# A change to a kernel

A Trainium2 kernel in Tile for eight cores. Each change is traced through the code before it is run; then its result is given, and at the end why.

## The inputs

From the reference program:

~~~python
D_MODEL = 1024
BATCH = 1
SEQ = 512
DEPTH = 1
CHUNK = 64
N_META = 16
HEAD_DIM = 64
N_Q_HEADS = 8
N_KV_HEADS = 2
Q_PER_KV = N_Q_HEADS // N_KV_HEADS
ATTN_WIDTH = N_Q_HEADS * HEAD_DIM
KV_WIDTH = N_KV_HEADS * HEAD_DIM
WINDOW = 128
WINDOW_CHUNKS = WINDOW // CHUNK
LRU_WIDTH = D_MODEL // 2
LRU_BLOCKS = 8
LRU_BLOCK = LRU_WIDTH // LRU_BLOCKS
CONV_WIDTH = 4
LRU_C = 8.0
MIX_WIDTH = ATTN_WIDTH + LRU_WIDTH
IN_WIDTH = ATTN_WIDTH + 2 * KV_WIDTH + 2 * LRU_WIDTH
D_FF = 2816
EPS = 1e-6
ATTN_SCALE = HEAD_DIM ** -0.5
NEG_INF = -1e30
kernel_name = "hymba_rglru_swa_sink_macaron"
_drawn_inputs = setup_float32
def setup_float32(seed: int = 0) -> dict:
    key = jax.random.key(0)
    ks = jax.random.split(key, 26)
    f32 = jnp.float32
    def nrm(k, shape, scale):
        return jax.random.normal(k, shape, f32) * scale
    def gain(k, shape):
        return 1.0 + 0.05 * jax.random.normal(k, shape, f32)
    a0 = jax.random.uniform(ks[14], (DEPTH, LRU_WIDTH), f32, minval=0.9, maxval=0.999)
    sig = a0 ** (1.0 / LRU_C)
    lru_lambda = jnp.log(sig) - jnp.log1p(-sig)
    return {
        "x": nrm(ks[0], (BATCH, SEQ, D_MODEL), 1.0),
        "meta_tokens": nrm(ks[1], (N_META, D_MODEL), 1.0),
        "ffn1_norm": gain(ks[2], (DEPTH, D_MODEL)),
        "ffn1_w_gate": nrm(ks[3], (DEPTH, D_MODEL, D_FF), D_MODEL ** -0.5),
        "ffn1_w_up": nrm(ks[4], (DEPTH, D_MODEL, D_FF), D_MODEL ** -0.5),
        "ffn1_w_down": nrm(ks[5], (DEPTH, D_FF, D_MODEL), D_FF ** -0.5),
        "mix_norm": gain(ks[6], (DEPTH, D_MODEL)),
        "w_in": nrm(ks[7], (DEPTH, D_MODEL, IN_WIDTH), D_MODEL ** -0.5),
        "attn_sinks": nrm(ks[8], (DEPTH, N_Q_HEADS), 1.0),
        "conv_w": nrm(ks[9], (DEPTH, CONV_WIDTH, LRU_WIDTH), CONV_WIDTH ** -0.5),
        "conv_b": nrm(ks[10], (DEPTH, LRU_WIDTH), 0.02),
        "lru_wa": nrm(ks[11], (DEPTH, LRU_BLOCKS, LRU_BLOCK, LRU_BLOCK), LRU_BLOCK ** -0.5),
        "lru_ba": nrm(ks[12], (DEPTH, LRU_BLOCKS, LRU_BLOCK), 0.02),
        "lru_wx": nrm(ks[13], (DEPTH, LRU_BLOCKS, LRU_BLOCK, LRU_BLOCK), LRU_BLOCK ** -0.5),
        "lru_bx": nrm(ks[15], (DEPTH, LRU_BLOCKS, LRU_BLOCK), 0.02),
        "lru_lambda": lru_lambda,
        "attn_out_norm": gain(ks[16], (DEPTH, ATTN_WIDTH)),
        "lru_out_norm": gain(ks[17], (DEPTH, LRU_WIDTH)),
        "w_out": nrm(ks[18], (DEPTH, MIX_WIDTH, D_MODEL), MIX_WIDTH ** -0.5),
        "ffn2_norm": gain(ks[19], (DEPTH, D_MODEL)),
        "ffn2_w_gate": nrm(ks[20], (DEPTH, D_MODEL, D_FF), D_MODEL ** -0.5),
        "ffn2_w_up": nrm(ks[21], (DEPTH, D_MODEL, D_FF), D_MODEL ** -0.5),
        "ffn2_w_down": nrm(ks[22], (DEPTH, D_FF, D_MODEL), D_FF ** -0.5),
        "final_norm": gain(ks[23], (D_MODEL,)),
    }
def setup_float32(seed=0):
    import zlib
    import numpy as np
    out = dict(_drawn_inputs(seed))
    spreads = {}
    factors = {'attn_sinks': 8.0, 'lru_ba': 8.0, 'lru_bx': 8.0, 'ffn2_norm': 3.917}
    for name, (base, spread) in spreads.items():
        noise = np.random.default_rng([zlib.crc32(name.encode()), seed]).standard_normal(out[name].shape)
        drawn = base * np.exp(spread * noise) if base else spread * noise
        out[name] = __import__('jax').numpy.asarray(drawn.astype(out[name].dtype))
    for name, factor in factors.items():
        out[name] = (out[name] * factor).astype(out[name].dtype)
    return out
def setup_inputs():
    return {k: jnp.asarray(v).astype(jnp.bfloat16) for k, v in setup_float32(0).items()}
~~~

## The kernel

This version passes the check below. Parts that the changes do not touch are left out, as marked.

~~~python
import math
from concourse import mybir
import concourse.bass as bass
from concourse.libnrt import PhysicalAddress
from concourse.masks import make_identity
from concourse.kernels.custom_comms.operand import DstId, remote_transfer
from concourse.replica_groups import get_dma_mask_from_physical, logical_to_physical_core_id
BF = mybir.dt.bfloat16
F = mybir.dt.float32
A = mybir.AluOpType
AF = mybir.ActivationFunctionType
AX = mybir.AxisListType
G8 = [list(range(8))]
EPS = 1e-6
FS = (128, 128, 96)
HW = (272, 256)
LN_EXP = "natural_log_exp_and_others"
def input_shard_spec():
    C = ("core_a", "core_b", "hbm")
    return {
        "ffn1_w_gate": (None, None, C),
        "ffn1_w_up": (None, None, C),
        "ffn1_w_down": (None, C, None),
        "ffn2_w_gate": (None, None, C),
        "ffn2_w_up": (None, None, C),
        "ffn2_w_down": (None, C, None),
    }
def kernel(tc, ins, outs):
    nc = tc.nc
    out = outs[0]
    V, S, P, T, Q = nc.vector, nc.scalar, nc.gpsimd, nc.tensor, nc.sync
    x, meta = ins["x"], ins["meta_tokens"]
    with tc.sbuf_pool(name="sb", bufs=1) as sb, \
# ... lines 34 to 36 left out
        with tc.manual_schedule():
            def bank(name, dt=F, n=512):
                return pp.tile([128, n], dt, name=name, tag="b")
            def dep(a, b, why="order"):
                tc.add_manual_dep(a.ins, b.ins.name, mybir.DependencyInfo(mybir.DependencyClass.Sync, mybir.DependencyReason.DATA), reason=why)
            bigs = []
            def big(out_, in_, after=None):
                i = Q.dma_start(out=out_, in_=in_)
                if len(bigs) >= 3:
                    dep(i, bigs[-3])
                if after is not None:
                    dep(i, after)
                bigs.append(i)
                return i
            S.preload_act_table(AF.Silu)
            zer = sb.tile([128, 180], BF, name="zer")
            V.memset(zer[:], 0.0)
            ones = sb.tile([128, 128], BF, name="ones")
            V.memset(ones[:], 1.0)
            hA_ = ph.tile([128, 512], F, name="hA", tag="hA")
            hB_ = ph.tile([128, 512], F, name="hB", tag="hB")
            hT = [t[:, 0:332].rearrange("p (c r) -> p c r", c=4) for t in (hA_, hB_)]
            def hcol(c):
                return hT[c // 4][:, c % 4, :]
            def warm2(n):
                t = bank("wm")
                for _ in range(n):
                    T.matmul(t[:, 0:180], ones[:], zer[:], start=True, stop=True)
            def warm(n, fresh=False, after=None):
                for k in range(n):
                    m = T.matmul(hA_[:, 332:512], ones[:], zer[:], start=fresh, stop=fresh, skip_group_check=True)
                    if after is not None and k == 0:
                        dep(m, after)
            xn = [sb.tile([128, 2, 1024], BF, name=f"xn{i}", tag=f"u{i}") for i in range(2)]
            xb = {3: xn[0][:, 0, :], 2: xn[0][:, 1, :], 1: xn[1][:, 0, :], 0: xn[1][:, 1, :]}
            xv = x[0, :, :].rearrange("(s b t) d -> b s t d", s=8, b=4)
            mn = sb.tile([16, 1024], BF, name="mn")
            par = sb.tile([52, 128], BF, name="par")
            wg1 = sb.tile([128, 8, 352], BF, name="wg1", tag="wg")
            wu1 = sb.tile([128, 8, 352], BF, name="wu1", tag="wu")
            wd1 = sb.tile([128, 3, 1024], BF, name="wd1", tag="wd1")
# ... lines 78 to 89 left out
            ident = sb.tile([128, 128], BF, name="ident")
            make_identity(nc, ident[:])
            epst = sb.tile([128, 1], F, name="epst")
            V.memset(epst[:], EPS)
            ssx = sb.tile([128, 5], F, name="ssx")
            V.memset(ssx[:], 0.0)
            nhalf = sb.tile([128, 5], F, name="nhalf")
            V.memset(nhalf[:], -0.5)
            tiny = sb.tile([128, 1], F, name="tiny")
            V.memset(tiny[:], 1.0 + 1.2e-7)
            den = sb.tile([128, 4], F, name="den")
            ssf = sb.tile([128, 4], F, name="ssf")
            sel16 = sb.tile([128, 16], BF, name="sel16")
            self_ = sb.tile([128, 16], F, name="self_")
            V.tensor_reduce(out=self_[:], in_=ident[:].rearrange("p (r m) -> p m r", r=8), axis=AX.X, op=A.add)
            V.tensor_scalar(out=sel16[:], in0=self_[:], scalar1=0.5, scalar2=None, op0=A.mult)
            selB = sb.tile([128, 2, 32], BF, name="selB")
# ... lines 107 to 109 left out
            gsel = sb.tile([128, 4, 32], F, name="gsel")
            gself = sb.tile([128, 32], F, name="gself")
            V.tensor_reduce(out=gself[:], in_=ident[:].rearrange("p (q m) -> p m q", q=4), axis=AX.X, op=A.add)
            V.tensor_copy(out=gsel[:], in_=gself[:].unsqueeze(1).to_broadcast([128, 4, 32]))
            id2 = sb.tile([128, 64], BF, name="id2")
            V.tensor_tensor(out=id2[:], in0=ident[:, 0:64], in1=ident[:, 64:128], op=A.add)
            sel3 = sb.tile([24, 3], BF, name="sel3")
            sel3f = sb.tile([24, 3], F, name="sel3f")
            V.tensor_reduce(out=sel3f[:], in_=ident[0:24, 0:24].rearrange("p (r m) -> p m r", r=8), axis=AX.X, op=A.add)
            V.tensor_scalar(out=sel3[:], in0=sel3f[:], scalar1=0.5, scalar2=None, op0=A.mult)
            ind = sb.tile([4, 332], BF, name="ind")
            V.tensor_copy(out=ind[:].rearrange("p (b r) -> p b r", b=4), in_=ident[0:4, 0:4].unsqueeze(2).to_broadcast([4, 4, 83]))
            V.memset(den[:], 0.0)
            mtab = sb.tile([128, 8], BF, name="mtab")
            V.memset(mtab[:], 0.0)
            V.memset(mtab[:, 0:1], -1e30 / 128)
            mrow = sb.tile([128, 128], BF, name="mrow")
# ... lines 127 to 129 left out
            xl = sb.tile([120, 1024], BF, name="xl")
            P.memset(xl[64:96, :], 0.0)
            qb = sb.tile([128, 4, 128], BF, name="qb")
            P.memset(qb[:], 0.0)
            oA = [sb.tile([128, 1024], BF, name=f"oA{i}") for i in range(4)]
            xt = sb.tile([128, 4, 86], BF, name="xt")
            P.memset(xt[:, :, 0:3], 0.0)
            b0 = sb.tile([128, 4, 64], F, name="b0")
            P.memset(b0[:], 0.0)
            d0 = sb.tile([128, 4, 9], F, name="d0")
# ... lines 140 to 147 left out
            rx = sb.tile([128, 5], F, name="rx")
            xnT = sb.tile([128, 8, 528], BF, name="xnT")
            g1 = sb.tile([128, 8], F, name="g1")
            def sumsq(col, src, n, eng):
                junk = wk.tile([128, 1024], BF, name="junk", bufs=2)
                if eng is S:
                    S.activation(out=junk[0:n], in_=src, func=AF.Square, accum_out=ssx[0:n, col:col + 1])
                else:
                    V.scalar_tensor_tensor(out=junk[0:n], in0=src, scalar=1.0, in1=src, op0=A.mult, op1=A.mult,
                                           accum_out=ssx[0:n, col:col + 1])
            def rstd(c0, c1):
                P.tensor_scalar(out=rx[:, c0:c1], in0=ssx[:, c0:c1], scalar1=1.0 / 1024, scalar2=EPS, op0=A.mult, op1=A.add)
                P.tensor_tensor(out=rx[:, c0:c1], in0=rx[:, c0:c1], in1=nhalf[:, c0:c1], op=A.pow)
            rbc = sb.tile([128, 528], F, name="rbc")
            def diag(col, n):
                dg = wk.tile([128, 128], BF, name="dg", bufs=5)
                V.tensor_scalar(out=dg[0:n, 0:n], in0=ident[0:n, 0:n], scalar1=rx[0:n, col:col + 1], scalar2=None, op0=A.mult)
                return dg
            def bcast(c0, c1, dgs):
                t = bank("rbc")
                for n, (a0, m, dg) in enumerate(dgs):
                    T.matmul(t[:, a0 - c0:a0 - c0 + m], ones[0:m, :], dg[0:m, 0:m], start=(n == 0), stop=(n == len(dgs) - 1),
                             skip_group_check=True)
                S.copy(out=rbc[:, c0:c1], in_=t[:, 0:c1 - c0])
            def xmm(b):
                ts = []
                for h in range(2):
                    t = bank("xt")
                    for c in range(4):
                        T.matmul(t[:, 128 * c:128 * c + 128], xb[b][:, 512 * h + 128 * c:512 * h + 128 * c + 128], ident[:],
                                 start=(c == 0), stop=(c == 3))
                    ts.append(t)
                return ts
            def xev(b, ts, h, eng):
                c0 = 16 + 128 * (3 - b)
                t = ts[h]
                if eng is V:
                    V.tensor_tensor(out=xnT[:, 4 * h:4 * h + 4, c0:c0 + 128], in0=t[:].rearrange("p (c r) -> p c r", c=4),
                                    in1=g1[:, 4 * h:4 * h + 4].unsqueeze(2).to_broadcast([128, 4, 128]), op=A.mult)
                else:
                    for c in range(4):
                        S.activation(out=xnT[:, 4 * h + c, c0:c0 + 128], in_=t[:, 128 * c:128 * c + 128], func=AF.Copy,
                                     scale=g1[:, 4 * h + c:4 * h + c + 1])
# ... lines 191 to 208 left out
            msel = sb.tile([128, 1], F, name="msel")
            V.tensor_copy(out=msel[:], in_=mtab[:, bass.ds(pid, 1)])
            V.tensor_scalar(out=mrow[:], in0=mrow[:], scalar1=msel[:], scalar2=None, op0=A.mult)
            rsel = sb.tile([120, 83], BF, name="rsel")
# ... lines 213 to 218 left out
            wqs = [sb.tile([128, 4, 512], BF, name=f"wqs{i}", tag=f"u{i}") for i in range(2)]
            wr = sb.tile([128, 8, 1280], BF, name="wr")
# ... lines 221 to 230 left out
            cb = sb.tile([4, 128], BF, name="cb")
            ba = sb.tile([4, 128], BF, name="ba")
            bx = sb.tile([4, 128], BF, name="bx")
# ... lines 234 to 236 left out
            act1 = sb.tile([128, 3, 528], BF, name="act1")
            actm = sb.tile([128, 3, 40], BF, name="actm")
            pm = sb.tile([40, 1024], BF, name="pm")
            pb = [sb.tile([128, 1024], BF, name=f"pb{b}", tag=f"pb{b}") for b in range(4)]
            rm = sb.tile([128, 1024], BF, name="rm")
            rh = sb.tile([24, 1024], BF, name="rh")
            rb = [sb.tile([128, 1024], BF, name=f"rb{b}", tag=f"rb{b}") for b in range(4)]
            rb0 = [sb.tile([128, 512], BF, name=f"rc0{h}", tag=f"rc0{h}") for h in range(2)]
            pb0 = [sb.tile([128, 512], BF, name=f"pc0{h}", tag=f"pc0{h}") for h in range(2)]
            def mm_half(w_, ts, mv, width):
                for k in range(8):
                    for f in range(3):
                        n = FS[f]
                        T.matmul(ts[f][0:n, 0:width], w_[:, k, 128 * f:128 * f + n], mv(k), start=(k == 0), stop=(k == 7),
                                 skip_group_check=True)
            def gsilu(f, gs, c0, width):
                n = FS[f]
                sg = wk.tile([128, 272], F, name="sg", bufs=6)
                V.tensor_tensor(out=sg[0:n, 0:width], in0=gs[f][0:n, 0:width], in1=rbc[0:n, c0:c0 + width], op=A.mult)
                S.activation(out=sg[0:n, 0:width], in_=sg[0:n, 0:width], func=AF.Silu)
                return sg
            def glu(f, sg, us, dst, width):
                n = FS[f]
                V.tensor_tensor(out=dst, in0=us[f][0:n, 0:width], in1=sg[0:n, 0:width], op=A.mult)
            def rcopy(e, dst, src, rs):
                if rs is None:
                    return V.tensor_copy(out=dst, in_=src) if e is V else S.copy(out=dst, in_=src)
                if e is V:
                    return V.tensor_scalar(out=dst, in0=src, scalar1=rs, scalar2=None, op0=A.mult)
                return S.activation(out=dst, in_=src, func=AF.Copy, scale=rs)
            def down(act_ap, wd, m, dst, rs=None):
                for c0, c1, e in ((0, 512, V), (512, 1024, S)):
                    t = bank("dn")
                    for f in range(3):
                        n = FS[f]
                        T.matmul(t[0:m, 0:c1 - c0], act_ap(f)[0:n], wd[0:n, f, c0:c1], start=(f == 0), stop=(f == 2))
                    rcopy(e, dst[0:m, c0:c1], t[0:m, 0:c1 - c0], rs)
            def down_mm(act_ap, wd, c0, c1):
                t = bank("dn")
                for f in range(3):
                    n = FS[f]
                    T.matmul(t[:, 0:c1 - c0], act_ap(f)[0:n], wd[0:n, f, c0:c1], start=(f == 0), stop=(f == 2))
                return t
            def mmf(w_, t, f, mv, width):
                n = FS[f]
                for k in range(8):
                    T.matmul(t[0:n, 0:width], w_[:, k, 128 * f:128 * f + n], mv(k), start=(k == 0), stop=(k == 7))
# ... lines 284 to 287 left out
            dgc = sb.tile([128, 16, 128], BF, name="dgc")
            us = []
            sgs = [gsilu(f, gs, 0, 272) for f in range(3)]
            def glu0(f):
                n = FS[f]
                glu(f, sgs[f], us, act1[0:n, f, 0:272], 272)
                V.tensor_tensor(out=actm[0:n, f, 0:16], in0=act1[0:n, f, 0:16], in1=rbc[0:n, 0:16], op=A.mult)
                V.tensor_tensor(out=actm[0:n, f, 16:40].rearrange("p (s j) -> p s j", s=8),
                                in0=act1[0:n, f, 0:128].rearrange("p (s t) -> p s t", s=8)[:, :, 13:16],
                                in1=rbc[0:n, 0:128].rearrange("p (s t) -> p s t", s=8)[:, :, 13:16], op=A.mult)
# ... lines 298 to 312 left out
            par_sb = sb.tile([128, 52], F, name="par_sb")
# ... lines 314 to 320 left out
            wab = sb.tile([128, 4, 128], BF, name="wab")
            wxb = sb.tile([128, 4, 128], BF, name="wxb")
# ... lines 323 to 327 left out
            def dgcp(i0, i1):
                for i in range(i0, i1):
                    P.tensor_scalar(out=dgc[:, i, :], in0=ident[:], scalar1=par_sb[:, 32 + i:33 + i], scalar2=None, op0=A.mult)
            def wload(w_, nm_):
                wv = ins[nm_][0].rearrange("(b h) i j -> h i b j", h=2)
                for h in range(2):
                    P.dma_start(out=w_[64 * h:64 * h + 64, :, 64 * h:64 * h + 64], in_=wv[h])
# ... lines 335 to 337 left out
            wq = [sb.tile([128, 4, 512], BF, name=f"wq{i}", tag=f"w{i}") for i in range(2)]
            def fold_win(k):
                V.tensor_scalar(out=wr[:, k, :], in0=wr[:, k, :], scalar1=gmix[:, k:k + 1], scalar2=None, op0=A.mult)
            gm8 = sb.tile([128, 8], F, name="gm8")
            V.tensor_scalar(out=gm8[:], in0=gmix, scalar1=0.125, scalar2=None, op0=A.mult)
            def fold_wq(k, e=V):
                if e is S:
                    S.activation(out=wq[k // 4][:, k % 4, :].rearrange("p (j h d) -> p j h d", j=4, h=2),
                                 in_=wqs[k // 4][:, k % 4, :].rearrange("p (h j d) -> p j h d", h=2, j=4),
                                 func=AF.Copy, scale=gm8[:, k:k + 1])
                    return
                V.tensor_scalar(out=wq[k // 4][:, k % 4, :].rearrange("p (j h d) -> p j h d", j=4, h=2),
                                in0=wqs[k // 4][:, k % 4, :].rearrange("p (h j d) -> p j h d", h=2, j=4),
                                scalar1=gmix[:, k:k + 1], scalar2=0.125, op0=A.mult, op1=A.mult)
            wo = sb.tile([128, 8, 1024], BF, name="wo")
            def fold_wo(k):
                g_ = ga[:, k:k + 1] if k < 4 else gl[:, k - 4:k - 3]
                V.tensor_scalar(out=wo[:, k, :], in0=wo[:, k, :], scalar1=g_, scalar2=None, op0=A.mult)
            for k in range(2):
                fold_win(k)
            with tc.collective(replica_groups=G8, shared_outs=[rm[:], rh[:]] + [r[:] for r in rb[1:] + rb0], sems=7) as cc:
                def send1(b):
                    i2 = cc.remote_dma_broadcast_einops(rb[b][:], pb[b][:], remote_sem=cc.sems[2 + b], rearrange="R (S p) f -> S (R p) f")
                    cc.wait_inc(cc.sems[2 + b], i2, acquire=[rb[b][:]])
                def blk(b):
                    return lambda f: act1[:, f, 16 + 128 * (3 - b):144 + 128 * (3 - b)]
                def hsum(b):
                    for c in range(8):
                        src = rb[b][:, 128 * c:128 * c + 128] if b else rb0[c // 4][:, 128 * (c % 4):128 * (c % 4) + 128]
                        T.matmul(hcol(c)[:, 16 * b:16 * b + 16], src, sel16[:],
                                 start=False, stop=(b == 0 and c % 4 == 3), skip_group_check=True)
                gs = []
                mv1 = lambda k: xnT[:, k, 272:528]
# ... lines 371 to 375 left out
                sgs = [gsilu(f, gs, 272, 256) for f in range(3)]
                i0 = cc.remote_dma_broadcast_einops(rm[:], pm[0:16, :], remote_sem=cc.sems[0], repeat="R p f -> S (R p) f")
                i1 = cc.remote_dma_broadcast_einops(rh[:], pm[16:40, :], remote_sem=cc.sems[1], rearrange="R (S p) f -> S (R p) f")
                cc.wait_inc(cc.sems[0], i0, acquire=[rm[:]])
                cc.wait_inc(cc.sems[1], i1, acquire=[rh[:]])
                dgcp(11, 13)
                fold_win(2)
# ... lines 383 to 403 left out
                wg2 = sb.tile([128, 8, 352], BF, name="wg2", tag="wg")
                wu2 = sb.tile([128, 8, 352], BF, name="wu2", tag="wu")
                wd2 = sb.tile([128, 3, 1024], BF, name="wd2", tag="wd2")
# ... lines 407 to 415 left out
                send1(1)
                tb = down_mm(blk(0), wd1, 0, 512)
                rcopy(V, pb0[0][:], tb[:], rx[:, 4:5])
                tb = down_mm(blk(0), wd1, 512, 768)
                rcopy(S, pb0[1][:, 0:256], tb[:, 0:256], rx[:, 4:5])
                tb = down_mm(blk(0), wd1, 768, 1024)
                ev0 = rcopy(S, pb0[1][:, 256:512], tb[:, 0:256], rx[:, 4:5])
                for h in range(2):
                    i2 = cc.remote_dma_broadcast_einops(rb0[h][:], pb0[h][:], remote_sem=cc.sems[(2, 6)[h]], rearrange="R (S p) f -> S (R p) f")
                    cc.wait_inc(cc.sems[(2, 6)[h]], i2, acquire=[rb0[h][:]])
                for i in range(4):
                    big(wo[:, 4 + i, :], ins["w_out"][0, 512 + 128 * i:640 + 128 * i, :], after=ev0)
# ... lines 428 to 439 left out
                snk_b = sb.tile([128, 4], BF, name="snk_b")
                for h in range(2):
                    P.dma_start(out=snk_b[64 * h:64 * h + 64, :], in_=ins["attn_sinks"][0, 4 * h:4 * h + 4].partition_broadcast(64))
                gfin = sb.tile([128, 256], BF, name="gfin")
                for q in range(4):
                    P.dma_start(out=gfin[32 * q:32 * q + 32, :], in_=ins["final_norm"][256 * q:256 * q + 256].partition_broadcast(32))
                sp = sb.tile([128, 4], F, name="sp")
                spm = sb.tile([128, 4], F, name="spm")
# ... lines 448 to 453 left out
            hb = sb.tile([128, 8, 83], BF, name="hb")
            sq = sb.tile([128, 8, 83], BF, name="sq")
            V.tensor_copy(out=hb[:, 0:4, :], in_=hT[0])
            S.copy(out=hb[:, 4:8, :], in_=hT[1])
            V.tensor_tensor(out=sq[:, 0:4, :], in0=hb[:, 0:4, :], in1=hb[:, 0:4, :], op=A.mult)
            S.activation(out=sq[:, 4:8, :], in_=hT[1], func=AF.Square)
            xp = bank("xp")
            xpv = xp[:, 0:332].rearrange("p (b r) -> p b r", b=4)
            def xproj(b):
                for c in range(8):
                    T.matmul(xpv[:, b, :], wr[:, c, 256 + 128 * b:384 + 128 * b], hb[:, c, :],
                             start=(b == 0 and c == 0), stop=(b == 3 and c == 7), skip_group_check=True)
            xproj(0)
            ssb = bank("ssb")
# ... lines 468 to 476 left out
            r1 = sb.tile([128, 83], F, name="r1")
            S.activation(out=r1[:], in_=ssb[:, 0:83], func=AF.Ln, bias=epst[:], scale=1.0 / 1024)
            S.activation(out=r1[:], in_=r1[:], func=AF.Exp, scale=-0.5)
            kt = sb.tile([128, 83], BF, name="kt")
            vt = sb.tile([83, 128], BF, name="vt")
            r1n = sb.tile([83, 1], F, name="r1n")
            r1q = sb.tile([128, 1], F, name="r1q")
            rj = sb.tile([128, 83], F, name="rj")
            kAll = sb.tile([128, 8, 64], BF, name="kAll")
            vAll = sb.tile([64, 8, 128], BF, name="vAll")
            cAll = sb.tile([128, 8, 8], F, name="cAll")
            cs_ = sb.tile([128, 8], F, name="cs_")
            with tc.collective(replica_groups=G8, shared_outs=[kAll[:], vAll[:], cAll[:]], sems=3) as cc:
                V.tensor_tensor(out=xt[:, :, 22:86], in0=xpv[:, :, 0:64], in1=r1[:, 0:64].unsqueeze(1).to_broadcast([128, 4, 64]), op=A.mult)
                gate_i = V.tensor_tensor(out=xt[:, :, 3:22], in0=xpv[:, :, 64:83], in1=r1[:, 64:83].unsqueeze(1).to_broadcast([128, 4, 19]), op=A.mult)
                V.tensor_tensor(out=kt[:], in0=kv[:, 0:83], in1=r1[:], op=A.mult)
                i0 = cc.remote_dma_broadcast_einops(kAll[:], kt[:, 0:64], remote_sem=cc.sems[0], repeat="R p f -> S p R f")
                cc.wait_inc(cc.sems[0], i0, acquire=[kAll[:]])
                V.scalar_tensor_tensor(out=rj[:, 0:64], in0=r1[:, 0:64], scalar=1.0, in1=id2[:], op0=A.mult, op1=A.mult, accum_out=r1q[:])
                V.scalar_tensor_tensor(out=rj[0:83, :], in0=r1[0:83, :], scalar=1.0, in1=ident[0:83, 0:83], op0=A.mult, op1=A.mult, accum_out=r1n[:])
# ... lines 497 to 500 left out
                kpr = sb.tile([128, 64], BF, name="kpr")
                vpr = sb.tile([80, 128], BF, name="vpr")
# ... lines 503 to 508 left out
                for b in range(2):
                    for c in range(8):
                        T.matmul(qpv[:, b, :], wq[c // 4][:, c % 4, 128 * b:128 * b + 128], hb[:, c, 0:64],
                                 start=(b == 0 and c == 0), stop=False, skip_group_check=True)
                xc_p = bank("xc_p")
                xcv = xc_p[:, 0:332].rearrange("p (b r) -> p b r", b=4)
# ... lines 515 to 518 left out
                for b in range(4):
                    for k in range(4):
                        T.matmul(xcv[:, b, :], dgc[:, 4 * k + b, :], xt[:, b, k:k + 83], start=False, stop=(b == 3 and k == 3), skip_group_check=True)
                xc = sb.tile([128, 4, 83], BF, name="xc")
                S.copy(out=xc[:], in_=xcv)
                for b in range(2, 4):
                    for c in range(8):
                        T.matmul(qpv[:, b, :], wq[c // 4][:, c % 4, 128 * b:128 * b + 128], hb[:, c, 0:64],
                                 start=(b == 0 and c == 0), stop=(b == 3 and c == 7), skip_group_check=True)
                for h in range(2):
                    ps = slice(64 * h, 64 * h + 64)
# ... lines 530 to 532 left out
                nm = sb.tile([128, 4], F, name="nm")
                pr = sb.tile([128, 4, 144], BF, name="pr")
                es = sb.tile([128, 4], F, name="es")
# ... lines 536 to 558 left out
                for b in range(4):
                    for c in range(8):
                        T.matmul(gpv[:, b, :], wr[:, c, 768 + 128 * b:896 + 128 * b], hb[:, c, 0:64],
                                 start=(b == 0 and c == 0), stop=(b == 3 and c == 7), skip_group_check=True)
                for i in range(2):
                    V.tensor_reduce(out=nm[:, 2 * i:2 * i + 2], in_=sps[i], axis=AX.X, op=A.max, negate=True)
                tr = sb.tile([128, 4, 83], F, name="tr")
                ti = sb.tile([128, 4, 83], F, name="ti")
                la = sb.tile([128, 4, 83], F, name="la")
                aa = sb.tile([128, 4, 83], F, name="aa")
                e2 = sb.tile([128, 4, 83], F, name="e2")
                uu = sb.tile([128, 4, 83], F, name="uu")
                def pexp(j):
                    S.activation(out=pr[:, j, :], in_=sps[j // 2][:, j % 2, :], func=AF.Exp, bias=nm[:, j:j + 1], scale=r1q[:],
                                 accum_out=den[:, j:j + 1])
# ... lines 574 to 578 left out
                nsnk = sb.tile([128, 4], F, name="nsnk")
# ... lines 580 to 582 left out
                vt_i()
                i1 = cc.remote_dma_broadcast_einops(vAll[:], vt[0:64, :], remote_sem=cc.sems[1], repeat="R p f -> S p R f")
                cc.wait_inc(cc.sems[1], i1, acquire=[vAll[:]])
                warm(18, after=la_i)
                S.activation(out=ti[:], in_=ti[:], func=AF.Ln, bias=1.0)
                S.activation(out=aa[:], in_=la[:], func=AF.Exp)
                V.tensor_tensor(out=e2[:], in0=aa[:], in1=aa[:], op=A.mult)
                S.activation(out=ti[:], in_=ti[:], func=AF.Exp, scale=-1.0)
                pexp(0)
                S.activation(out=e2[:], in_=e2[:], func=AF.Ln, scale=-1.0, bias=tiny[:])
                su_i = S.activation(out=e2[:], in_=e2[:], func=AF.Exp, scale=0.5)
                gt = sb.tile([128, 4, 64], F, name="gt")
                gw = sb.tile([128, 4, 64], F, name="gw")
                V.tensor_tensor(out=gt[:], in0=gpv, in1=r1[:, 0:64].unsqueeze(1).to_broadcast([128, 4, 64]), op=A.mult)
                P.tensor_tensor(out=gw[:], in0=gt[:], in1=gt[:], op=A.mult)
                P.tensor_scalar(out=gw[:], in0=gw[:], scalar1=0.044715, scalar2=1.0, op0=A.mult, op1=A.add)
                P.tensor_tensor(out=gw[:], in0=gw[:], in1=gt[:], op=A.mult)
                ac = sb.tile([128, 4, 64], F, name="ac")
                ao = sb.tile([128, 4, 64], F, name="ao")
                V.tensor_copy(out=b0[:, :, 0:1], in_=aa[:, :, 19:20])
                V.memset(aa[:, :, 0:1], 0.0)
                V.memset(aa[:, :, 19:20], 0.0)
                V.tensor_copy(out=ao[:], in_=aa[:, :, 19:83])
                V.tensor_tensor(out=uu[:], in0=ti[:], in1=xc[:], op=A.mult)
                V.tensor_tensor_scan(out=ac[:].rearrange("p b t -> p (b t)"), data0=ao[:].rearrange("p b t -> p (b t)"),
                                     data1=b0[:].rearrange("p b t -> p (b t)"), initial=0.0, op0=A.mult, op1=A.add)
                V.tensor_tensor(out=uu[:], in0=uu[:], in1=e2[:], op=A.mult)
                d1 = sb.tile([128, 4, 9], F, name="d1")
                hh = sb.tile([128, 4, 83], F, name="hh")
                V.tensor_tensor_scan(out=hh[:].rearrange("p b t -> p (b t)"), data0=aa[:].rearrange("p b t -> p (b t)"),
                                     data1=uu[:].rearrange("p b t -> p (b t)"), initial=0.0, op0=A.mult, op1=A.add)
                V.tensor_copy(out=cs_[:, 0:4].unsqueeze(2), in_=ac[:, :, 63:64])
                cs_i = V.tensor_copy(out=cs_[:, 4:8].unsqueeze(2), in_=hh[:, :, 82:83])
                i0 = cc.remote_dma_broadcast_einops(cAll[:], cs_[:], remote_sem=cc.sems[2], repeat="R p f -> S p R f")
                cc.wait_inc(cc.sems[2], i0, acquire=[cAll[:]])
                big(w2[1][0][:, 4:8, :], w2[1][1][:, 4:8, :], after=cs_i)
                big(wd2[:, 0:2, :], ins["ffn2_w_down"][0, 0:256, :].rearrange("(k p) f -> p k f", p=128), after=cs_i)
                big(wd2[0:96, 2, :], ins["ffn2_w_down"][0, 256:352, :], after=cs_i)
                V.tensor_copy(out=d1[:, :, 0:1], in_=hh[:, :, 15:16])
                V.tensor_copy(out=vpr[0:64, :], in_=vAll[:, bass.ds(pidv, 1), :].rearrange("p o f -> p (o f)"))
                S.activation(out=es[:], in_=es[:], func=AF.Exp)
                warm(22, after=su_i)
                for j in range(1, 4):
                    pexp(j)
                S.activation(out=gw[:], in_=gw[:], func=AF.Exp, scale=-2.0 * math.sqrt(2.0 / math.pi))
                S.activation(out=gw[:], in_=gw[:], func=AF.Ln, bias=1.0)
                S.activation(out=gw[:], in_=gw[:], func=AF.Exp, scale=-1.0)
            V.tensor_tensor(out=den[:], in0=den[:], in1=es[:], op=A.add)
            V.reciprocal(out=den[:], in_=den[:])
            for j in range(4):
                V.tensor_scalar(out=pr[:, j, :], in0=pr[:, j, :], scalar1=den[:, j:j + 1], scalar2=None, op0=A.mult)
            t1 = [bank("t1a", BF, 512), bank("t1b", BF, 512)]
            pt = [sb.tile([80, 512], BF, name=f"pt{a}") for a in range(2)]
            for k in range(6):
                P.tensor_scalar(out=wu2[:, k, :], in0=wu2[:, k, :], scalar1=g2[:, k:k + 1], scalar2=None, op0=A.mult)
            for j in range(4):
                for a in range(2):
                    T.transpose(t1[a][0:80, 128 * j:128 * j + 128], pr[:, j, 64 - 64 * a:144 - 64 * a], ident[:])
            S.copy(out=pt[0][:], in_=t1[0][0:80, :])
            V.tensor_copy(out=d0[:, :, 1:9], in_=cAll[:, :, 0:4].rearrange("p r b -> p b r"))
            V.tensor_copy(out=d1[:, :, 1:9], in_=cAll[:, :, 4:8].rearrange("p r b -> p b r"))
            cc_ = sb.tile([128, 4, 9], F, name="cc_")
            V.tensor_tensor_scan(out=cc_[:].rearrange("p b t -> p (b t)"), data0=d0[:].rearrange("p b t -> p (b t)"),
                                 data1=d1[:].rearrange("p b t -> p (b t)"), initial=0.0, op0=A.mult, op1=A.add)
            car = sb.tile([128, 4], F, name="car")
            V.tensor_copy(out=car[:].unsqueeze(2), in_=cc_[:, :, bass.ds(pid, 1)])
            V.tensor_copy(out=pt[1][:], in_=t1[1][0:80, :])
            yl = sb.tile([128, 4, 64], F, name="yl")
            V.tensor_tensor(out=yl[:], in0=ac[:], in1=car[:].unsqueeze(2).to_broadcast([128, 4, 64]), op=A.mult)
            V.tensor_tensor(out=gt[:], in0=gw[:], in1=gt[:], op=A.mult)
            V.tensor_tensor(out=yl[:], in0=yl[:], in1=hh[:, :, 19:83], op=A.add)
            V.tensor_tensor(out=yl[:], in0=yl[:], in1=gt[:], op=A.mult)
            for k in range(6, 8):
                fold_wo(k)
            warm2(6)
            yp = bank("yp")
            for a, v_ in ((0, vt), (1, vpr)):
                for h in range(2):
                    T.matmul(yp[64 * h:64 * h + 64, 0:256], v_[0:80, 64 * h:64 * h + 64],
                             pt[a][:].rearrange("p (j h q) -> p j h q", j=4, h=2)[:, :, h, :],
                             start=(a == 0), stop=(a == 1), skip_group_check=True)
            ypv = yp[:, 0:256].rearrange("p (j q) -> p j q", j=4)
            sqa = sb.tile([128, 4, 64], BF, name="sqa")
            S.activation(out=sqa[:], in_=ypv, func=AF.Square)
            warm2(6)
            ssa = bank("ssa")
            for j in range(4):
                T.matmul(ssa[:, 0:64], ones[:], sqa[:, j, :], start=(j == 0), stop=(j == 3))
            sql = sb.tile([128, 4, 64], BF, name="sql")
            ra = sb.tile([128, 64], F, name="ra")
            S.activation(out=ra[:], in_=ssa[:, 0:64], func=AF.Ln, bias=epst[:], scale=1.0 / 512)
            S.activation(out=ra[:], in_=ra[:], func=AF.Exp, scale=-0.5)
            S.activation(out=sql[:], in_=yl[:], func=AF.Square)
            ya = sb.tile([128, 4, 64], BF, name="ya")
            V.tensor_tensor(out=ya[:], in0=ypv, in1=ra[:].unsqueeze(1).to_broadcast([128, 4, 64]), op=A.mult)
            def wout(k0, y, last):
                for c in range(8):
                    for k in range(4):
                        T.matmul(hcol(c)[:, 0:64], wo[:, k0 + k, 128 * c:128 * c + 128], y[:, k, :],
                                 start=False, stop=(last and k == 3 and c % 4 == 3), skip_group_check=True)
            warm2(4)
            ssl = bank("ssl")
            for j in range(4):
                T.matmul(ssl[:, 0:64], ones[:], sql[:, j, :], start=(j == 0), stop=(j == 3))
            wout(0, ya, False)
            rl = sb.tile([128, 64], F, name="rl")
            S.activation(out=rl[:], in_=ssl[:, 0:64], func=AF.Ln, bias=epst[:], scale=1.0 / 512)
            S.activation(out=rl[:], in_=rl[:], func=AF.Exp, scale=-0.5)
            yb = sb.tile([128, 4, 64], BF, name="yb")
            V.tensor_tensor(out=yb[:], in0=yl[:], in1=rl[:].unsqueeze(1).to_broadcast([128, 4, 64]), op=A.mult)
            def fold_g2(k):
                V.tensor_scalar(out=wg2[:, k, :], in0=wg2[:, k, :], scalar1=g2[:, k:k + 1], scalar2=None, op0=A.mult)
            for k in range(6):
                fold_g2(k)
            for k in range(6, 8):
                S.activation(out=wu2[:, k, :], in_=wu2[:, k, :], func=AF.Copy, scale=g2[:, k:k + 1])
            wout(4, yb, True)
            RW = ((48, 16), (0, 48))
            h2a = [sb.tile([128, 8, 8, w], BF, name=f"h2a{i}", tag=("u0", "wd1")[i]) for i, (_, w) in enumerate(RW)]
            hi = [sb.tile([128, 8, w], BF, name=f"hi{i}") for i, (_, w) in enumerate(RW)]
            hf = sb.tile([128, 8, 64], BF, name="hf")
            lo = sb.tile([128, 8, 64], BF, name="lo")
            sq2 = sb.tile([128, 8, 64], BF, name="sq2")
            r2 = sb.tile([128, 64], F, name="r2")
            r2A = sb.tile([128, 8, 64], F, name="r2A")
            C0, C1 = slice(0, 4), slice(4, 8)
            S.copy(out=hi[0][:, C0, :], in_=hT[0][:, :, 48:64])
            S.copy(out=hf[:, C0, :], in_=hT[0][:, :, 0:64])
            V.tensor_copy(out=hi[0][:, C1, :], in_=hT[1][:, :, 48:64])
            V.tensor_copy(out=hf[:, C1, :], in_=hT[1][:, :, 0:64])
            S.activation(out=sq2[:, C0, :], in_=hf[:, C0, :], func=AF.Square)
            S.activation(out=sq2[:, C1, :], in_=hf[:, C1, :], func=AF.Square)
            for i, cs in enumerate((C0, C1)):
                V.tensor_tensor(out=lo[:, cs, :], in0=hT[i][:, :, 0:64], in1=hf[:, cs, :], op=A.subtract)
            V.tensor_copy(out=hi[1][:], in_=hf[:, :, 0:48])
            for k in range(6, 8):
                fold_g2(k)
            ss2 = bank("ss2")
            for c in range(8):
                T.matmul(ss2[:, 0:64], ones[:], sq2[:, c, :], start=(c == 0), stop=(c == 7))
            S.activation(out=r2[:], in_=ss2[:, 0:64], func=AF.Ln, bias=epst[:], scale=1.0 / 1024)
            S.activation(out=r2[:], in_=r2[:], func=AF.Exp, scale=-0.5)
            rc = [sb.tile([128, 1024], BF, name=f"rc{b}", tag=f"rb{b}") for b in range(4)]
            pc = [sb.tile([128, 1024], BF, name=f"pc{b}", tag=f"pb{b}") for b in range(4)]
            rc0 = [sb.tile([128, 512], BF, name=f"rc0{h}", tag=f"rc0{h}") for h in range(2)]
            pc0 = [sb.tile([128, 512], BF, name=f"pc0{h}", tag=f"pc0{h}") for h in range(2)]
            act2 = sb.tile([128, 3, 512], BF, name="act2")
            rf = sb.tile([128, 4], F, name="rf")
            ot = [sb.tile([128, 256], BF, name=f"ot{g}") for g in range(4)]
            S.preload_act_table(AF.Silu)
            with tc.collective(replica_groups=G8, shared_outs=[h[:] for h in h2a] + [r2A[:]] + [r[:] for r in rc[1:] + rc0] + [o[:] for o in oA], sems=13) as cc:
                def sendh(i):
                    i0 = cc.remote_dma_broadcast_einops(h2a[i][:], hi[i][:], remote_sem=cc.sems[i], repeat="R p c f -> S p R c f")
                    cc.wait_inc(cc.sems[i], i0, acquire=[h2a[i][:]])
                sendh(0)
                i0 = cc.remote_dma_broadcast_einops(r2A[:], r2[:], remote_sem=cc.sems[10], repeat="R p f -> S p R f")
                cc.wait_inc(cc.sems[10], i0, acquire=[r2A[:]])
                sendh(1)
                fpA = ph.tile([128, 512], F, name="fpA", tag="hA")
                fpB = ph.tile([128, 512], F, name="fpB", tag="hB")
                fps = [fpB[:, 256:512], fpB[:, 0:256], fpA[:, 256:512], fpA[:, 0:256]]
                P0 = (0, 0, 0, 16)
                def resid(b, v):
                    r0 = 16 * b - P0[b]
                    for cp in range(2):
                        for q in range(4):
                            T.matmul(fps[b][32 * q:32 * q + 32, 128 * cp:128 * cp + 128], v[:, 2 * q + cp, r0:r0 + 32], ident[:],
                                     start=(b % 2 == 1 and v is hf and cp == 0), stop=False, skip_group_check=True)
                for b in (3, 2, 1, 0):
                    resid(b, hf)
                resid(3, lo)
                resid(2, lo)
                def mv2(i):
                    return lambda k: h2a[i][:, :, k, :].rearrange("p s (b t) -> p b s t", t=16)
                def send2(b):
                    i2 = cc.remote_dma_broadcast_einops(rc[b][:], pc[b][:], remote_sem=cc.sems[2 + b], rearrange="R (S p) f -> S (R p) f")
                    cc.wait_inc(cc.sems[2 + b], i2, acquire=[rc[b][:]])
                def blk2(b):
                    return lambda f: act2[:, f, 128 * ((b + 1) % 4):128 * ((b + 1) % 4) + 128]
                def fsum(b):
                    for q in range(4):
                        src = rc[b][:, 256 * q:256 * q + 256] if b else rc0[q // 2][:, 256 * (q % 2):256 * (q % 2) + 256]
                        T.matmul(fps[b][32 * q:32 * q + 32, :], selB[:, P0[b] // 16, :], src,
                                 start=False, stop=(b % 2 == 0), skip_group_check=True)
                def fsq(n):
                    junk = wk.tile([128, 256], BF, name="fjunk")
                    S.activation(out=junk[:], in_=fps[n], func=AF.Square, accum_out=ssf[:, n:n + 1])
                def final(n):
                    ft = wk.tile([128, 256], F, name="ft")
                    V.tensor_tensor(out=ft[:], in0=fps[n], in1=gfin[:], op=A.mult)
                    t = bank("fs")
                    T.matmul(t[:, 0:1], gsel[:].rearrange("p a m -> p (a m)"), ssf[:, n:n + 1], start=True, stop=True)
                    S.activation(out=rf[:, n:n + 1], in_=t[:, 0:1], func=AF.Ln, bias=epst[:], scale=1.0 / 1024)
                    S.activation(out=rf[:, n:n + 1], in_=rf[:, n:n + 1], func=AF.Exp, scale=-0.5)
                    return V.tensor_scalar(out=ot[n][:], in0=ft[:], scalar1=rf[:, n:n + 1], scalar2=None, op0=A.mult)
                ov = out[0, :, :].rearrange("(r b t) f -> b r t f", r=8, b=4)
                def gather(bs, engines, stores):
                    for arm in tc.SwitchCoreId(engines):
                        rank = arm.logical % 8
                        root = logical_to_physical_core_id(arm.logical - rank, arm.node_id_4, trn_type="TRN2")
                        to = PhysicalAddress.from_phys(root, node_id=arm.node_id_4)
                        mask = get_dma_mask_from_physical(arm.pa.phys, root)
                        eng = [e for e in range(16) if mask >> e & 1][:8]
                        for b in bs:
                            p0 = P0[b]
                            cc.remote_dma_fused([
                                remote_transfer(dst_ids=[DstId(rid=to.rid, pnc=to.pnc)],
                                                dma_engine_mask=sum(1 << e for e in eng[2 * q:2 * q + 2]),
                                                remote_sem=cc.sems[6 + b].sem,
                                                src=ot[b][32 * q + p0:32 * q + p0 + 16, :],
                                                dst=oA[b][16 * rank:16 * rank + 16, 256 * q:256 * q + 256])
                                for q in range(4)], local_sem=cc.sems[11])
                            if rank == 0:
                                cc.wait_inc(cc.sems[6 + b], 64, acquire=[oA[b][:]])
                        if rank == 0:
                            for b in stores:
                                Q.dma_start(out=ov[b], in_=oA[b][:])
                def gate2(f, i, gs):
                    n = FS[f]
                    r0, w = RW[i]
                    rv = r2A[0:n, :, r0:r0 + w].rearrange("p s (b t) -> p b s t", t=16)
                    v4 = lambda t: t.rearrange("p (b s t) -> p b s t", s=8, t=16)
                    sg = wk.tile([128, 384], F, name="sg2", bufs=6)
                    o = sg[0:n, 0:8 * w]
                    V.tensor_tensor(out=v4(o), in0=v4(gs[f][0:n, 0:8 * w]), in1=rv, op=A.mult)
                    S.activation(out=o, in_=o, func=AF.Silu)
                    P.tensor_tensor(out=v4(o), in0=v4(o), in1=rv, op=A.mult)
                    return sg
                def up2(f, i, us, sg, cols):
                    n = FS[f]
                    for a, e in cols:
                        V.tensor_tensor(out=act2[0:n, f, 128 * i + a:128 * i + e], in0=us[f][0:n, a:e], in1=sg[0:n, a:e], op=A.mult)
                gs, us, sgs = [], [], []
                for f in range(3):
                    gs.append(bank("g2p"))
                    mmf(wg2, gs[f], f, mv2(0), 128)
                    sgs.append(gate2(f, 0, gs))
                for f in range(3):
                    us.append(bank("u2p"))
                    mmf(wu2, us[f], f, mv2(0), 128)
                    up2(f, 0, us, sgs[f], [(0, 128)])
                gs, us, sgs = [], [], []
                resid(1, lo)
                resid(0, lo)
                for f in range(3):
                    gs.append(bank("g2p"))
                    mmf(wg2, gs[f], f, mv2(1), 384)
                    sgs.append(gate2(f, 1, gs))
                down(blk2(3), wd2, 128, pc[3])
                S.preload_act_table_set(LN_EXP)
                send2(3)
                for f in range(3):
                    us.append(bank("u2p"))
                    mmf(wu2, us[f], f, mv2(1), 384)
                    up2(f, 1, us, sgs[f], [(0, 384)] if f < 2 else [(256, 384), (128, 256), (0, 128)])
                    if f == 1:
                        fsum(3)
                        fsq(3)
                final(3)
                gather([3], [mybir.EngineType.Pool], [])
                down(blk2(2), wd2, 128, pc[2])
                send2(2)
                down(blk2(1), wd2, 128, pc[1])
                send2(1)
                tb = down_mm(blk2(0), wd2, 0, 512)
                V.tensor_copy(out=pc0[0][:], in_=tb[:])
                tb = down_mm(blk2(0), wd2, 512, 768)
                S.copy(out=pc0[1][:, 0:256], in_=tb[:, 0:256])
                fsum(2)
                tb = down_mm(blk2(0), wd2, 768, 1024)
                S.copy(out=pc0[1][:, 256:512], in_=tb[:, 0:256])
                for h in range(2):
                    i2 = cc.remote_dma_broadcast_einops(rc0[h][:], pc0[h][:], remote_sem=cc.sems[(2, 12)[h]], rearrange="R (S p) f -> S (R p) f")
                    cc.wait_inc(cc.sems[(2, 12)[h]], i2, acquire=[rc0[h][:]])
                fsq(2)
                final(2)
                fsum(1)
                fsq(1)
                final(1)
                fsum(0)
                fsq(0)
                final(0)
                gather([2, 1, 0], [mybir.EngineType.Pool, mybir.EngineType.SP], [3, 2, 1, 0])
                cc.wait_inc(cc.sems[11], 32, acquire_for_writing=[o[:] for o in ot])
~~~

## The check

Each version is built for the chip and then run in the instruction-level simulator with its race detector on. The run must end, and the outputs must be finite and agree with the reference within bounds. A version can fail by a data race, a semaphore race, a deadlock, NaN or inf, wrong values, a read of memory that it has not written, or a refusal by the build. The simulator fills memory that was never written with NaN and refuses most reads of bytes that still belong to an earlier tile. Tile gives a tile its slot at its first write; tiles of one tag take their slots in the order in which the code first writes them, while other ready work may be reordered; a deadlock over slots is found when the kernel is built. The race detector takes semaphore waits and drains, with what follows from them, as order. Queue order serves between TensorE's matmuls and transposes, except in the row-tile case below; on another engine it does not order a compute instruction's write after an earlier compute instruction's read, whatever the distance. It also counts as data races, when nothing orders them, two engines on one PSUM bank and 32-partition quadrant, reads included; two matmuls from different row tiles of one tiling mode into one bank and quadrant; and two Pool instructions in which different Q7 cores both read or both write the same 16 partitions, the cores being counted from each operand's start partition. A wait on an engine's compute instruction covers its earlier compute instructions. Most reads of SBUF or PSUM bytes last written under another tensor's name are refused, padding included.

## Change 1, to the kernel above

~~~diff
--- before.py
+++ after.py
@@ -785,6 +785,9 @@
                         eng = [e for e in range(16) if mask >> e & 1][:8]
                         for b in bs:
                             p0 = P0[b]
+                            if rank == 0:
+                                cc.wait_inc(cc.sems[6 + b], 56, acquire=[oA[b][:]])
+                                continue
                             cc.remote_dma_fused([
                                 remote_transfer(dst_ids=[DstId(rid=to.rid, pnc=to.pnc)],
                                                 dma_engine_mask=sum(1 << e for e in eng[2 * q:2 * q + 2]),
@@ -792,11 +795,16 @@
                                                 src=ot[b][32 * q + p0:32 * q + p0 + 16, :],
                                                 dst=oA[b][16 * rank:16 * rank + 16, 256 * q:256 * q + 256])
                                 for q in range(4)], local_sem=cc.sems[11])
-                            if rank == 0:
-                                cc.wait_inc(cc.sems[6 + b], 64, acquire=[oA[b][:]])
+                        if rank and stores:
+                            cc.wait_inc(cc.sems[11], 32, acquire_for_writing=[o[:] for o in ot])
                         if rank == 0:
                             for b in stores:
-                                Q.dma_start(out=ov[b], in_=oA[b][:])
+                                st = Q.dma_start(out=ov[b][1:8], in_=oA[b][16:128, :])
+                                if b == 3:
+                                    dep(st, last)
+                                for q in range(4):
+                                    Q.dma_start(out=out[0, 16 * b:16 * b + 16, 256 * q:256 * q + 256],
+                                                in_=ot[b][32 * q + P0[b]:32 * q + P0[b] + 16, :])
                 def gate2(f, i, gs):
                     n = FS[f]
                     r0, w = RW[i]
@@ -850,7 +858,7 @@
                 S.copy(out=pc0[1][:, 0:256], in_=tb[:, 0:256])
                 fsum(2)
                 tb = down_mm(blk2(0), wd2, 768, 1024)
-                S.copy(out=pc0[1][:, 256:512], in_=tb[:, 0:256])
+                last = S.copy(out=pc0[1][:, 256:512], in_=tb[:, 0:256])
                 for h in range(2):
                     i2 = cc.remote_dma_broadcast_einops(rc0[h][:], pc0[h][:], remote_sem=cc.sems[(2, 12)[h]], rearrange="R (S p) f -> S (R p) f")
                     cc.wait_inc(cc.sems[(2, 12)[h]], i2, acquire=[rc0[h][:]])
@@ -863,4 +871,3 @@
                 fsq(0)
                 final(0)
                 gather([2, 1, 0], [mybir.EngineType.Pool, mybir.EngineType.SP], [3, 2, 1, 0])
-                cc.wait_inc(cc.sems[11], 32, acquire_for_writing=[o[:] for o in ot])
~~~

### Trace

1. The diff, in order.
 a. In `gather`, the rank 0 arm no longer sends. It runs `cc.wait_inc(cc.sems[6 + b], 56, acquire=[oA[b][:]])` and `continue`.
 b. The old rank 0 wait for 64 after the send goes away.
 c. Arms with rank nonzero and a non-empty `stores` wait for 32 on `cc.sems[11]`, acquiring `ot` for writing.
 d. The rank 0 store shrinks to `ov[b][1:8]` from `oA[b][16:128, :]`. For b == 3 it gains `dep(st, last)`.
 e. Four stores per b take rank 0's rows straight from `ot[b]` to `out`.
 f. `last` names the ScalarE copy into `pc0[1][:, 256:512]`.
 g. The common wait for 32 on `cc.sems[11]` at the end is removed.

2. The value 56. Each block's send holds four transfers, and each has a mask of two engines, `eng[2 * q:2 * q + 2]`. The old total of 64 over 8 senders gives 8 per sender, that is 4 transfers times 2 engines. With ranks 1 to 7 sending, 7 × 8 = 56. For b = 3 the semaphore is `sems[9]`, and for b = 2, 1, 0 it is `sems[8]`, `sems[7]`, `sems[6]`. The other uses in this collective are 0, 1, 10, the block semaphores 2 + b for b = 3, 2, 1 (5, 4, 3), 2, 12 and 11. None collides, and each gather semaphore is awaited at its full count, so no partial arrival can satisfy it.

3. Which bytes of `oA` are now valid on rank 0? Rank r writes rows 16r to 16r+15 in four column blocks of 256. Ranks 1 to 7 cover rows 16 to 127 and columns 0 to 1023. Rows 0 to 15 have no writer after the change. The store reads `oA[b][16:128, :]`, 112 rows, so the unwritten rows are not read. The suspicion of NaN from rows 0 to 15 is met by that slice.

4. Shapes and destination rows. `ov` is `(r b t) f -> b r t f` with r = 8, b = 4, t = 16, so the row is 64r + 16b + t. `ov[b][1:8]` is 7 × 16 × 1024, matching 112 rows. For r = 0 the rows are 16b to 16b+15, which is `out[0, 16 * b:16 * b + 16, ...]`. For b = 3 these are rows 48 to 63; the other store begins at 64 + 48 = 112. The two destinations are disjoint, and the four column blocks cover 0 to 1023.

5. The source partitions of the local stores. The old self-send used `ot[b][32 * q + p0:32 * q + p0 + 16, :]` with `p0 = P0[b]`. The new store uses `32 * q + P0[b]`. For b = 3, q = 3 this is 112 to 127, inside 128; for b = 0, q = 0 it is 0 to 15. Column block q pairs with 256q in both. Each piece is [16, 256] in bf16 on both sides, so no cast is asked of the SP queue. Values agree.

6. Is `ot[b]` ready at the local read? `final(n)` writes it by `V.tensor_scalar(out=ot[n][:], ...)`. All four calls precede the second `gather`, where `stores` is [3, 2, 1, 0]. The reads are plain `Q.dma_start` of a tile, so the RAW dependency on VectorE is tracked and becomes a semaphore wait. No later instruction writes `ot`.

7. The local semaphore. On a nonzero rank the first gather adds 8 to `sems[11]`, and the second adds 24, making 32. The wait sits after the `for b in bs` loop under `if rank and stores`. In the first call `stores` is [], so no wait occurs with only 8 sent. In the second call it follows the last send. On rank 0 nothing increments `sems[11]`; an unconditional wait for 32 would have hung there, and exactly that wait is the one removed. Its job, covering the outgoing reads of `ot`, has no subject on rank 0, and on the others it is done in the arm.

8. Can rank 0's Pool block too early now that no send precedes its wait? In the first gather, the wait for `sems[9]` needs ot[3] from ranks 1 to 7. Those need `fsum(3)`, which needs every core's `send2(3)`. On rank 0 `send2(3)` stands before `gather([3], ...)` in the code, so it is already issued. The other ranks' first gather does not need rank 0's `send2(2)`. The second gather follows the sends of blocks 2, 1 and both halves of 0. The waits 8, 7, 6 therefore depend only on sends issued before them. The Pool work of `gate2` also stands before `gather([3], ...)`, so no Pool compute is trapped behind the wait. No cycle forms.

9. `last` and the dependency. The helper is `dep(a, b)`, where `big` calls `dep(i, bigs[-3])` to put i after an earlier DMA; so `dep(st, last)` makes the store wait for the ScalarE copy. That copy stands before the second gather and needs only `tb`, from local matmuls. It cannot wait on a store. The name is bound before the second call; in the first call the loop over `stores` is empty and never evaluates it. The parameter `last` of `wout` is separate. SP waiting on ScalarE is an ordinary semaphore edge, although it is placed inside an arm that only rank 0 runs: a wait consumes nothing, so other cores lose nothing by skipping it.

10. Order of the `oA` store after the remote writes. The acquire for `oA[3]` runs on Pool in the first gather, and for 2, 1, 0 in the second; the `Q` stores follow and read the acquired tile, so a Pool to SP edge arises. Dropping rank 0's self-send removes one writer and adds no access to `oA`. For DMA completion the Trainium skill's DMA page says that data has landed only at the full increment; 56 is now that full count. How the collective resets its semaphores at exit is not printed; the full count on every core that received increments is awaited before it.

11. Weighing. The riskiest new access is the read of `oA[b]` after only 56 increments, closed by the slice `oA[b][16:128, :]` and by the `continue` that keeps rank 0 from sending. Second is the moved wait on `sems[11]`, closed by 8 + 24 = 32 on the seven sending ranks. What remains is how the builder treats a wait for a local semaphore in several arms, which the printed lines do not show to be at fault. The forecast is that the version passes.

Verdict before the run: it passes the check (chance of passing: 82 in 100).

### Result

The version passed the check.

## Why change 1 passed

A near version deadlocked:

~~~text
concourse.bass_interp.DeadlockException: Deadlock detected!
 Core 0 deadlocked waiting for Sem96 (barrier_Pool_Activation_PE_DVE_SP_gather), sem=3 is_ge 4 in instruction I-12916
 Core 0 deadlocked waiting for Sem97 (barrier_Pool_Activation_PE_DVE_SP_release), sem=0 is_ge 1 in instruction I-12910
~~~

From that version to this one:

~~~diff
--- before.py
+++ after.py
@@ -796,4 +796,6 @@
                                                 dst=oA[b][16 * rank:16 * rank + 16, 256 * q:256 * q + 256])
                                 for q in range(4)], local_sem=cc.sems[11])
+                        if rank and stores:
+                            cc.wait_inc(cc.sems[11], 32, acquire_for_writing=[o[:] for o in ot])
                         if rank == 0:
                             for b in stores:
@@ -870,3 +872,2 @@
                 final(0)
                 gather([2, 1, 0], [mybir.EngineType.Pool, mybir.EngineType.SP], [3, 2, 1, 0])
-                cc.wait_inc(cc.sems[11], 32, acquire_for_writing=[o[:] for o in ot])
~~~

The most fragile place is rank 0's local send count. With `continue`, rank 0 sends nothing, so no `local_sem=cc.sems[11]` increment occurs on that core. Ranks 1 to 7 gain 4 transfers × 2 engines = 8 per block, which is 32 over four blocks.

The near version kept `cc.wait_inc(cc.sems[11], 32, ...)` after the second `gather` for every core. By default a `wait_inc` only declares a count, but every count announced so is waited for at the end of a Tile kernel. This settled fact about the tools decides the case: core 0 announced 32 and could receive 0. The message names core 0 alone, with one barrier's gather semaphore at `sem=3 is_ge 4` and its release semaphore at `sem=0 is_ge 1`. At the gather three of four arrivals had come, so one engine was missing. The message does not name `sems[11]`, but all that the repair takes from core 0 is that announcement.

The passing version announces the 32 under `if rank and stores:`, so only sending cores expect it. Arms may announce different totals, and the join pads rank 0.

Receiving is consistent too. Rank 0 announces 7 × 8 = 56 per block and reads only `oA[b][16:128, :]`, while its own rows come from `ot[b]` after `final`.

On a chip. No chip run of this version is shown, and a pass in the simulator leaves that open.

The trace in hindsight. Step 7 decided it: rank 0 never increments `cc.sems[11]`, and 8 + 24 = 32 on the other ranks. Its words that the unconditional wait "would have hung there" misplace the stop: the declaration executes nothing, and the count is waited for at the kernel's end. For the same reason the covering is not "done in the arm" on the other ranks: nothing later writes `ot`, so their 32 too is waited for only at the end.

Step 10 is false in "runs on Pool" and "a Pool to SP edge arises": `wait_inc` holds no engine by default, and the `oA` stores themselves wait for the 56.

Step 8 treats the waits as able to hold Pool, which they cannot; its finding of no cycle stands.

The result settles step 11's doubt about announcing `sems[11]` only in the arms of ranks 1 to 7.

To carry over. When one rank stops sending to itself, recount both semaphores per rank, the receiver's and the sender's local one, and check that no core announces a count that nothing, on it or on a peer, will supply by the kernel's end.
